# A change to a kernel

A Trainium2 kernel in Tile. Each change is traced through the code before it is run; then its result is given, and at the end why.

## The inputs

From the reference program:

~~~python
D_MODEL = 1024
BATCH = 1
SEQ = 256
DEPTH = 2
N_MEM = 256
NSA_HEADS = 8
NSA_KV_GROUPS = 2
NSA_HEAD_DIM = 64
NSA_CMP_LEN = 32
NSA_CMP_STRIDE = 16
NSA_CMP_HIDDEN = 256
NSA_SEL_LEN = 64
NSA_SEL_TOPK = 16
NSA_WINDOW = 512
NSA_Q_BLOCK = 64
NSA_Q_W = NSA_HEADS * NSA_HEAD_DIM
NSA_KV_W = NSA_KV_GROUPS * NSA_HEAD_DIM
RWKV_HEADS = 4
RWKV_HEAD_DIM = 64
RWKV_W = RWKV_HEADS * RWKV_HEAD_DIM
RWKV_DECAY_RANK = 64
RWKV_ICLR_RANK = 64
RWKV_GATE_RANK = 128
RWKV_LN_EPS = 64e-5
RWKV_SPLIT_SIZES = (RWKV_W, RWKV_W, RWKV_W, RWKV_DECAY_RANK, RWKV_ICLR_RANK, RWKV_GATE_RANK)
RWKV_SHIFT_W = 3 * RWKV_W + RWKV_DECAY_RANK + RWKV_ICLR_RANK + RWKV_GATE_RANK
S5_GROUPS = 16
S5_GROUP_WIDTH = 16
S5_STATE = 64
S5_W = S5_GROUPS * S5_GROUP_WIDTH
XA_HEADS = 4
XA_HEAD_DIM = 64
XA_W = XA_HEADS * XA_HEAD_DIM
D_FF = -(-8 * D_MODEL // (3 * 256)) * 256
IN_SPLIT_SIZES = (NSA_Q_W, 6 * NSA_KV_W, 3 * NSA_HEADS, RWKV_SHIFT_W, S5_W, 3 * D_MODEL)
ROPE_THETA = 10000.0
~~~

The reference program's inputs, by name, type and shape:

~~~text
x: float32 [1, 256, 1024]
mem: float32 [1, 256, 1024]
norm_gains: float32 [2, 6, 1024]
mem_norm: float32 [2, 1024]
w_in: float32 [2, 1024, 5656]
nsa_cmp_pos_k: float32 [2, 32, 64]
nsa_cmp_pos_v: float32 [2, 32, 64]
nsa_ck_w1: float32 [2, 2048, 256]
nsa_ck_w2: float32 [2, 256, 64]
nsa_cv_w1: float32 [2, 2048, 256]
nsa_cv_w2: float32 [2, 256, 64]
rwkv_mu: float32 [2, 1024]
rwkv_w0: float32 [2, 256]
rwkv_w2: float32 [2, 64, 256]
rwkv_a0: float32 [2, 256]
rwkv_a2: float32 [2, 64, 256]
rwkv_g2: float32 [2, 128, 256]
rwkv_k_k: float32 [2, 256]
rwkv_k_a: float32 [2, 256]
rwkv_r_k: float32 [2, 4, 64]
rwkv_ln_w: float32 [2, 256]
rwkv_ln_b: float32 [2, 256]
s5_lam_re: float32 [2, 16, 64]
s5_lam_im: float32 [2, 16, 64]
s5_log_dt: float32 [2, 16]
s5_b_re: float32 [2, 16, 64, 16]
s5_b_im: float32 [2, 16, 64, 16]
s5_c_re: float32 [2, 16, 16, 64]
s5_c_im: float32 [2, 16, 16, 64]
s5_d: float32 [2, 16, 16]
s5_w_glu: float32 [2, 256, 256]
w_up_nsa: float32 [2, 512, 1024]
w_up_rwkv: float32 [2, 256, 1024]
w_up_s5: float32 [2, 256, 1024]
w_out: float32 [2, 1024, 1024]
xa_w_q: float32 [2, 1024, 256]
xa_w_k: float32 [2, 1024, 256]
xa_w_v: float32 [2, 1024, 256]
xa_w_o: float32 [2, 256, 1024]
ffn_w_gate: float32 [2, 1024, 2816]
ffn_w_up: float32 [2, 1024, 2816]
ffn_w_down: float32 [2, 2816, 1024]
~~~

## The kernel

This version passes the check below. Parts that the changes do not touch are left out, as marked.

~~~python
import math
from contextlib import ExitStack
import numpy as np
import concourse.bass as bass
import concourse.tile as tile
from concourse import mybir
F = mybir.dt.float32
R = mybir.dt.float32r
I32 = mybir.dt.int32
AF = mybir.ActivationFunctionType
OP = mybir.AluOpType
AX = mybir.AxisListType
PSUM = bass.MemoryType.PSUM
L = 2
D = 1024
S = 256
P = 128
KT = D // P
DFF = 2816
NF = DFF // P
CDEC = math.exp(-0.5)
SCALE = 64 ** -0.5
NEG = -1e30
EPS = 1e-6
LN_EPS = 64e-5
CONST_COLS = {}
# ... lines 27 to 29 left out
    def add(name, a):
        a = np.asarray(a, np.float32).reshape(P, -1)
        CONST_COLS[name] = (sum(x.shape[1] for x in parts), a.shape[1])
        parts.append(a)
# ... lines 34 to 66 left out
def _cols(v):
    out = []
    for l in range(L):
        parts = []
        def add(name, a):
            COLS[name] = (sum(x.shape[1] for x in parts), a.shape[1])
            parts.append(a)
# ... lines 74 to 76 left out
        add("gm", col(v["mem_norm"][l]))
        add("mu", col(v["rwkv_mu"][l]))
        for n in ("w0", "a0", "k_k", "k_a", "ln_w", "ln_b"):
            add(n, col(v["rwkv_" + n][l]))
        add("r_k", col(v["rwkv_r_k"][l].reshape(-1)))
        add("lr", col(v["s5_lam_re"][l].reshape(-1)))
        add("li", col(v["s5_lam_im"][l].reshape(-1)))
        add("ldt", col(np.repeat(v["s5_log_dt"][l], 64)))
        add("s5d", col(v["s5_d"][l].reshape(-1)))
        add("posk", v["nsa_cmp_pos_k"][l].reshape(16, P).T)
        add("posv", v["nsa_cmp_pos_v"][l].reshape(16, P).T)
        out.append(np.concatenate(parts, 1))
    return np.ascontiguousarray(np.stack(out))
MATS = {}
def _mats(v):
    out = []
    for l in range(L):
        parts = []
        def add(name, a):
            a = a.reshape(P, -1)
            MATS[name] = (sum(x.shape[1] for x in parts), a.shape[1])
            parts.append(a)
        add("wa2", np.concatenate([v["rwkv_w2"][l], v["rwkv_a2"][l]], 0))
        add("g2", v["rwkv_g2"][l])
        add("ckw2", v["nsa_ck_w2"][l].reshape(2, P, 64).transpose(1, 0, 2))
        add("cvw2", v["nsa_cv_w2"][l].reshape(2, P, 64).transpose(1, 0, 2))
        for n in ("re", "im"):
            b = v["s5_b_" + n][l]
            B = np.zeros((4, 2, 16, 2, 2, 64), np.float32)
            C = np.zeros((2, 64, 8, 2, 16), np.float32)
            c = v["s5_c_" + n][l]
            for g in range(16):
                j, e = g // 2, g % 2
                B[j % 4, e, :, j // 4, e, :] = b[g].T
                C[e, :, j, e, :] = c[g].T
            add("B" + n, B.reshape(P, -1))
            add("C" + n, C.reshape(P, -1))
        add("glu", v["s5_w_glu"][l].reshape(2, P, 256).transpose(1, 0, 2))
        out.append(np.concatenate(parts, 1))
    return np.ascontiguousarray(np.stack(out))
def _ctiles(w):
    l, k, n = w.shape
    return w.reshape(l, k // P, P, n // P, P).transpose(0, 3, 2, 1, 4).reshape(l, n // P, P, k)
def _rows(w):
    l, k, n = w.shape
    return w.reshape(l, k // P, P, n).transpose(0, 2, 1, 3)
U = 1024
Z_ORDER = (6, 7, 2, 3, 0, 1, 4, 5, 8, 9)
KV2 = ((0, 3), (3, 6), (6, 8))
UNITS = {}
def _weights(v):
    parts = []
    def add(name, a):
        l, n, _, k = a.shape
        UNITS[name] = (sum(x.shape[1] for x in parts), n, k)
        if k < U:
            a = np.concatenate([a, np.zeros((l, n, P, U - k), a.dtype)], -1)
        parts.append(a)
    def rows(w, per):
        r = _rows(w)
        l, _, k, n = r.shape
# ... lines 138 to 145 stand in the diff
    add("kv2", r.reshape(L, P, 3, 840).transpose(0, 2, 1, 3))
    mg = _ctiles(w[:, :, o_mg:])
    add("mg", mg[:, 8:])
    un = v["w_up_nsa"].reshape(L, 2, 4, 64, D).transpose(0, 2, 1, 3, 4).reshape(L, 512, D)
    up = _ctiles(np.concatenate([un, v["w_up_rwkv"], v["w_up_s5"]], 1))
    add("up", np.stack([mg[:, :8], up], 2).reshape(L, 16, P, U))
# ... lines 152 to 160 stand in the diff
def layout(v):
    a = {"consts": CONSTS, "cols": _cols(v), "mats": _mats(v), "w": _weights(v)}
    a["x"] = v["x"].reshape(S, D)
    a["mem"] = v["mem"].reshape(S, D)
    a["gains"] = v["norm_gains"]
    a["w1"] = np.stack([_rows(v["nsa_ck_w1"]), _rows(v["nsa_cv_w1"])], 1)
    return {k: np.ascontiguousarray(x) for k, x in a.items()}
def body(tc, t, dbg):
    nc = tc.nc
    V, A, G, PE = nc.vector, nc.scalar, nc.gpsimd, nc.tensor
    V, A, G, PE = (WRAP(e) if WRAP else e for e in (V, A, G, PE))
    def phz(s):
        PHASE[0] = s
    ctx = ExitStack()
    const = ctx.enter_context(tc.tile_pool(name="const", bufs=1))
    wp = ctx.enter_context(tc.tile_pool(name="wp", bufs=2))
    ap = ctx.enter_context(tc.tile_pool(name="ap", bufs=1))
    pp = ctx.enter_context(tc.tile_pool(name="pp", bufs=1, space=PSUM))
    RAWS, AHEAD = 2, 3
    uid = [0]
    BUFS = {"tiny": 20, "b1": 8, "b2": 19, "b4": 6, "b8": 4}
    def nm(s):
        uid[0] += 1
        return f"{s}_{uid[0]}"
    def sb(shape, dt=F, tag=None, bufs=None):
        n = 1
        for s_ in shape[1:]:
            n *= s_
        if tag is None:
            for k_, w_ in (("tiny", 64), ("b1", 256), ("b2", 512), ("b4", 1024), ("b8", 2048)):
                if n <= w_:
                    tag = k_
                    break
            bufs = BUFS[tag]
        return ap.tile(list(shape), dt, tag=tag, name=nm(tag), bufs=bufs or 1)
    def ps(shape=(P, 512), tag="px", bufs=6, dt=F):
        return pp.tile(list(shape), dt, tag=tag, name=nm(tag), bufs=bufs)
    def dump(name, a):
        if name in dbg:
            nc.sync.dma_start(dbg[name], a)
    cst = const.tile([P, CONSTS.shape[1]], F, name="cst")
    nc.sync.dma_start(cst, t["consts"])
    C = {k_: cst[:, o:o + n] for k_, (o, n) in CONST_COLS.items()}
    ident = C["I"]
    def tr(out, in_):
        k = in_.shape[0]
        n = 1
        p0 = 0
        PE.transpose(out, in_, ident[:k, :k])
    def split(dst_h, dst_l, src):
        A.activation(dst_h, src, AF.Copy)
        V.tensor_sub(dst_l, src, dst_h.bitcast(F))
    def load_raw(src, n):
        raw = wp.tile([P, n], F, tag="raw", name=nm("raw"), bufs=RAWS)
        nc.sync.dma_start(raw, src)
        return raw
    class Weights:
        def __init__(self, order):
            self.todo = order
            self.ready = []
            self.raw = None
            self.n = 0
        def ahead(self, d):
            while self.n < len(self.todo) and len(self.ready) < d:
                l, u, k = self.todo[self.n]
                if self.raw is None:
                    two = self.n + 1 < len(self.todo) and self.todo[self.n + 1] == (l, u + 1, k)
                    raw = wp.tile([P, 2, U], F, tag="raw", name=nm("raw"), bufs=RAWS)
                    m = 2 if two else 1
                    nc.sync.dma_start(raw[:, :m, :k], t["w"][l, u:u + m, :, :k].rearrange("c p k -> p c k"))
                    src, self.raw = raw[:, 0, :k], raw[:, 1, :k] if two else None
                else:
                    src, self.raw = self.raw, None
                h = wp.tile([P, U], R, tag="wh", name=nm("wh"), bufs=AHEAD + 1)
                lo = wp.tile([P, U], R, tag="wl", name=nm("wl"), bufs=AHEAD + 1)
                split(h[:, :k], lo[:, :k], src)
                self.ready.append((h, lo))
# ... lines 238 to 243 left out
        def cols(self):
            return tuple(a.rearrange("p (a b) -> p a b", b=P) for a in self.get())
        def rows(self, per, n):
            h, lo = self.get()
            return [(h[:, q * n:(q + 1) * n], lo[:, q * n:(q + 1) * n]) for q in range(per)]
    def mm3(out, lh, ll, rh, rl, start, stop):
        PE.matmul(out, lh, rh, start=start, stop=False)
        PE.matmul(out, lh, rl, start=False, stop=False)
        PE.matmul(out, ll, rh, start=False, stop=stop)
    def wstat(out, w, xT, nk=KT, k0=0, start=True, stop=True):
        for k in range(nk):
            mm3(out, w[0][:, k0 + k, :], w[1][:, k0 + k, :], xT[0][:, k, :], xT[1][:, k, :],
                start and k == 0, stop and k == nk - 1)
    def rsqrt(h, n):
        i = sb([P, n], I32)
        V.tensor_scalar(i, h.bitcast(I32), 1, None, op0=OP.logical_shift_right)
        V.tensor_scalar(i, i, -1.0, -554214945.0, op0=OP.mult, op1=OP.add)
        y = i.bitcast(F)
        for it in range(3):
            q = sb([P, n])
            if n == 1:
                V.scalar_tensor_tensor(q, y, h, y, op0=OP.mult, op1=OP.mult)
            else:
                V.tensor_tensor(q, y, y, op=OP.mult)
                V.tensor_tensor(q, q, h, op=OP.mult)
            y2 = sb([P, n])
            V.scalar_tensor_tensor(y2, q, -1.5, y, op0=OP.add, op1=OP.mult)
            y = y2
        return y
    def rstd_of(sq, n=1, inv=1.0 / D, eps=EPS):
        h = sb([P, n])
        V.tensor_scalar(h, sq, 0.5 * inv, 0.5 * eps, op0=OP.mult, op1=OP.add)
        return rsqrt(h, n)
    def scaled(x):
        y = sb([P, D])
        a = sb([P, 1])
# ... lines 280 to 298 stand in the diff
            self.junk = sb([P, 512])
        def half(self, i, y):
            sl = slice(i * 512, (i + 1) * 512)
            A.activation(self.junk, y, AF.Square, accum_out=self.a[:, i:i + 1])
            V.tensor_mul(self.yg[:, sl], y, self.g[:, sl])
        def end(self):
            s1 = sb([P, 1])
            V.tensor_add(s1, self.a[:, 0:1], self.a[:, 1:2])
            r = rstd_of(s1)
            for i in range(2):
                sl = slice(i * 512, (i + 1) * 512)
                V.scalar_tensor_tensor(self.x[:, sl], self.yg[:, sl], r, self.x[:, sl], op0=OP.mult, op1=OP.add)
    def gain_row(l, n):
        g = sb([P, D])
        src = t["gains"][l, n]
        nc.scalar.dma_start(g, bass.AP(tensor=src.tensor, offset=src.offset, ap=[[0, P], [1, D]]))
        return g
    def gstt(out, a, sc, b, op0, op1):
        u = sb([P] + list(out.shape[1:]))
        G.tensor_scalar(u, a, sc, None, op0=op0)
        G.tensor_tensor(out, u, b, op=op1)
    def exp_small(x, n):
# ... lines 321 to 323 left out
        G.tensor_scalar(kf, xc, 1.4426950408889634, 12582912.0, op0=OP.mult, op1=OP.add)
# ... lines 325 to 335 left out
        ka, kb = k(), k()
        G.tensor_scalar(ka, kf, 0.5, 12582912.0, op0=OP.mult, op1=OP.add)
        G.tensor_scalar(ka, ka, -12582912.0, None, op0=OP.add)
        G.tensor_sub(kb, kf, ka)
        for z in (ka, kb):
# ... lines 341 to 344 left out
            G.tensor_mul(q2, q, i.bitcast(F))
            q = q2
        return q
    def params(l):
        cols = sb([P, t["cols"].shape[2]], F, "cols", 2)
        nc.scalar.dma_start(cols, t["cols"][l])
        mats = sb([P, t["mats"].shape[2]], F, "mats", 1)
        nc.scalar.dma_start(mats, t["mats"][l])
        c = {k_: cols[:, o:o + n] for k_, (o, n) in COLS.items()}
        m = {k_: mats[:, o:o + n] for k_, (o, n) in MATS.items()}
        return c, m
    def rwkv(st, c, m):
        half = sb([P, 8])
        V.tensor_scalar(half[:, 0:2], c["w0"], 0.5, None, op0=OP.mult)
        V.tensor_scalar(half[:, 2:4], c["a0"], 0.5, None, op0=OP.mult)
        V.tensor_scalar(half[:, 4:6], c["k_a"], 0.5, None, op0=OP.mult)
# ... lines 361 to 367 left out
        A.activation(sg, gl, AF.Tanh, scale=0.5)
        V.tensor_scalar(sg, sg, 1.0, 0.5, op0=OP.add, op1=OP.mult)
        yield
        pw, pa, pg = ps([P, 2, S]), ps([P, 2, S]), ps([P, 2, S])
# ... lines 372 to 385 left out
        V.tensor_scalar(sw, sw, 1.0, None, op0=OP.add)
# ... lines 387 to 395 left out
        A.activation(di, cs4, AF.Exp, scale=0.5 * CDEC)
# ... lines 397 to 413 left out
        rn = rsqrt(nv, 8)
        yield
        pt = ps([4, S])
# ... lines 417 to 424 left out
        kk = sb([P, 2, S])
# ... lines 426 to 432 left out
        ch = lambda a: a.rearrange("p j (c t) -> p j c t", t=64)
        V.scalar_tensor_tensor(ta, ta, 1.0, kk, op0=OP.add, op1=OP.mult)
# ... lines 435 to 461 left out
        def extra():
# ... lines 463 to 465 left out
            for src in (bt, kt_, v.rearrange("p j (c t) -> p j c t", t=64)):
                pt = ps([P, 2, 2, P])
# ... lines 468 to 494 left out
        for lv in range(6):
# ... lines 496 to 500 left out
            X = sb([P, 8, 64])
# ... lines 502 to 511 left out
            pq = ps([P, 2, 8, 32])
# ... lines 513 to 523 left out
        for _ in ex:
# ... lines 525 to 529 left out
        for cc in range(4):
# ... lines 531 to 536 left out
            rs = sb([P, 2, 64])
# ... lines 538 to 545 left out
            if cc < 3:
                pS = ps([P, 2, 64])
# ... lines 548 to 560 left out
            py = ps([P, 2, 64])
# ... lines 562 to 574 left out
        V.tensor_reduce(mn, ys, axis=AX.X, op=OP.add)
# ... lines 576 to 581 left out
        V.tensor_reduce(vr, y2, axis=AX.X, op=OP.add)
# ... lines 583 to 586 left out
        pt = ps([P, 2, S])
# ... lines 588 to 597 left out
        h, lo = sb([P, 2, S], R), sb([P, 2, S], R)
        split(h, lo, yo)
        st["yr"] = h, lo
    def s5_params(st, c, m):
# ... lines 602 to 608 left out
        th = tn()
        G.tensor_mul(th, c["li"], dt_)
        k = tn()
        G.tensor_scalar(k, th, 0.15915494309189535, 12582912.0, op0=OP.mult, op1=OP.add)
# ... lines 613 to 656 left out
        G.tensor_tensor(tmp, Ci, bcast(ci), op=OP.mult)
# ... lines 658 to 660 left out
        G.tensor_tensor(tmp, Cr, bcast(ci), op=OP.mult)
        G.tensor_tensor(tmp2, Ci, bcast(cr), op=OP.mult)
        gstt(CC[:, 2], tmp, -1.0, tmp2, op0=OP.mult, op1=OP.subtract)
        yield
        E0, W = sb([P, 2, 8, 32], F), sb([P, 2, 8, 8], F)
# ... lines 666 to 688 left out
        eng.tensor_tensor(u, x1, s_, op=OP.mult)
        eng.tensor_tensor(o0, o0, u, op=OP.subtract)
        eng.tensor_tensor(o1, x1, c_, op=OP.mult)
        eng.tensor_tensor(w, x0, s_, op=OP.mult)
        eng.tensor_tensor(o1, o1, w, op=OP.add)
    def s5(st, c, m):
# ... lines 695 to 697 left out
        def table(j):
            Ej = sb([P, 2, S])
            E0, W = E
# ... lines 701 to 708 left out
        u = st["u5"]
# ... lines 710 to 712 left out
        for j in range(8):
            q = slice(32 * (j % 4), 32 * (j % 4) + 32)
# ... lines 715 to 719 left out
            if j < 7:
                tables.append(table(j + 1))
# ... lines 722 to 729 left out
            mb = mag[:, j:j + 1].to_broadcast([P, S])
# ... lines 731 to 749 left out
        pg = ps([P, 2, S])
        glu = m["glu"].rearrange("p (k n) -> p k n", n=256)
        for J in range(2):
            for k in range(2):
                PE.matmul(pg[:, J], glu[:, k, J * P:(J + 1) * P], yg[:, k], start=k == 0, stop=k == 1)
        th = sb([P, 2, S])
        A.activation(th, pg, AF.Tanh, scale=0.25)
        V.scalar_tensor_tensor(th, th, 1.0, yg, op0=OP.add, op1=OP.mult)
        h, lo = sb([P, 2, S], R), sb([P, 2, S], R)
        A.activation(h, th, AF.Copy, scale=0.25)
        V.scalar_tensor_tensor(lo, th, 0.25, h.bitcast(F), op0=OP.mult, op1=OP.subtract)
        st["y5"] = h, lo
    def gelu2(x, shape):
        t1, t2 = sb(shape), sb(shape)
        A.activation(t1, x, AF.Square)
        V.tensor_scalar(t1, t1, 0.044715, 1.0, op0=OP.mult, op1=OP.add)
        V.tensor_mul(t1, t1, x)
        A.activation(t2, t1, AF.Tanh, scale=math.sqrt(2 / math.pi))
# ... lines 768 to 783 stand in the diff
                for wh, wl in W.rows(per, elems):
# ... lines 785 to 826 stand in the diff
                    V.tensor_copy(gt[g * 64:g * 64 + 64, 2 * i + cp].rearrange("p r b -> p (r b)"),
                                  ng[cp * 64:cp * 64 + 64, g * 12:g * 12 + 12])
        st["kr"], st["VS"], st["gt"] = kr, VS, gt
    def nsa(l, st, c, m):
        while "q" not in st:
            yield
        qu, qr = st["q"]
        qT, qrT = sb([P, 4, S]), sb([P, 4, S])
        for src, dst in ((qu, qT), (qr, qrT)):
            for r2 in range(2):
                pt = ps([P, 2, S])
                for rr in range(2):
                    for i in range(2):
                        tr(pt[:, rr, i * P:(i + 1) * P], src[i][:, 2 * r2 + rr].rearrange("p g d -> p (g d)"))
                A.activation(dst[:, 2 * r2:2 * r2 + 2], pt, AF.Copy)
                yield
        while "kvc" not in st:
# ... lines 844 to 846 left out
        for kv in range(2):
            pt = ps([P, S])
            for i in range(2):
                tr(pt[:, i * P:(i + 1) * P], kvc[i][:, kv])
# ... lines 851 to 853 left out
            for g in range(2):
                q = slice(g * 64, g * 64 + 64)
                T = sb([P, S])
                A.activation(T[0:64], pt[q], AF.Copy)
                V.tensor_copy(T[64:128, 0:255], pt[q, 1:256])
                src = bass.AP(tensor=T.tensor, offset=T.offset, ap=[T.ap[0], [2, 16], [16, 15]])
                V.tensor_tensor(FF[:, :, g, 0:15], src, pos[:, :, None].to_broadcast([P, 16, 15]), op=OP.add)
# ... lines 861 to 868 left out
        A.activation(H4.rearrange("p a b c -> p (a b c)"), ph_.rearrange("p a b -> p (a b)"), AF.Copy)
        yield
        phT = ps([P, 2, 2, 32])
        for kv in range(2):
            for ht in range(2):
                PE.matmul(phT[:, kv, ht], H4[:, kv, ht], C["I4"], start=True, stop=True)
# ... lines 875 to 896 left out
        kr, VS, gt = st["kr"], st["VS"], st["gt"]
        kT = sb([P, 2, S])
        pt = ps([P, 2, S])
# ... lines 900 to 904 left out
        pS = ps([P, 4, 4, 16])
        for ch in range(4):
# ... lines 907 to 913 left out
        mx = sb([P, 16])
        V.tensor_reduce(mx, Pc, axis=AX.X, op=OP.max)
        V.tensor_tensor(Pc, Pc, mx[:, :, None].to_broadcast([P, 16, 16]), op=OP.subtract)
        A.activation(Pc, Pc, AF.Exp)
        sm = sb([P, 16])
        V.tensor_reduce(sm, Pc, axis=AX.X, op=OP.add)
# ... lines 920 to 927 left out
        def scores(ch, br):
            nk = 64 * (ch + 1)
            PP = sb([P, 4, S])
            mx, sm = sb([P, 4]), sb([P, 4])
            for r2 in range(2):
                pS = ps([P, 2, S])
# ... lines 934 to 938 left out
                V.tensor_tensor(pS[:, :, nk - 64:nk], pS[:, :, nk - 64:nk],
                                C["cau"][:, None, :].to_broadcast([P, 2, 64]), op=OP.add)
                V.tensor_reduce(mx[:, 2 * r2:2 * r2 + 2], pS[:, :, 0:nk], axis=AX.X, op=OP.max)
                V.tensor_scalar(mx[:, 2 * r2:2 * r2 + 2], mx[:, 2 * r2:2 * r2 + 2], -SCALE, None, op0=OP.mult)
                for rr in range(2):
                    r = 2 * r2 + rr
                    A.activation(PP[:, r, 0:nk], pS[:, rr, 0:nk], AF.Exp, scale=SCALE, bias=mx[:, r:r + 1],
                                 accum_out=sm[:, r:r + 1])
            V.reciprocal(sm, sm)
            V.tensor_mul(sm, sm, gt[:, ch, :, 1 + br])
            for r in range(4):
                V.tensor_scalar(PP[:, r, 0:nk], PP[:, r, 0:nk], sm[:, r:r + 1], None, op0=OP.mult)
            return PP
        steps = [(ch, br) for ch in range(4) for br in range(2)]
# ... lines 953 to 955 left out
        py = None
        for n, (ch, br) in enumerate(steps):
# ... lines 958 to 960 left out
            nk = 64 * (ch + 1)
            nb = (nk + P - 1) // P
            if br == 0:
                pc_ = ps([16, 4, P])
                for r in range(4):
                    tr(pc_[:, r], Pc[:, ch * 4 + r])
                PcT = sb([16, 4, P])
                A.activation(PcT, pc_, AF.Copy)
            pTs = []
            for kb in range(nb):
                w = min(P, nk - kb * P)
                pt = ps([P, 4, P])
                for r in range(4):
                    tr(pt[0:w, r], PP[:, r, kb * P:kb * P + w])
                pT = sb([P, 4, P])
                if kb == 0:
                    A.activation(pT[0:w], pt[0:w], AF.Copy)
                else:
                    V.tensor_copy(pT[0:w], pt[0:w])
                pTs.append((w, pT))
            yield
            if br == 0:
                py = ps([P, 4, 64], tag="mm", bufs=2)
                for g in range(2):
                    q = slice(g * 64, g * 64 + 64)
                    PE.matmul(py[q], vc[0:15, q], PcT[0:15, :, q], start=True, stop=False)
            for kb, (w, pT) in enumerate(pTs):
                for g in range(2):
                    q = slice(g * 64, g * 64 + 64)
                    PE.matmul(py[q], VS[0:w, kb, br, q], pT[0:w, :, q], start=False, stop=br == 1 and kb == nb - 1)
            if br == 1:
                sl = slice(ch * 64, ch * 64 + 64)
                A.activation(y_h[:, :, sl], py, AF.Copy)
                V.tensor_sub(y_l[:, :, sl], py, y_h[:, :, sl].bitcast(F))
            yield
        st["yn"] = y_h, y_l
    order = []
    def units(l, *names):
        for n in names:
# ... lines 1000 to 1009 stand in the diff
    def drive(main, sides):
        sides = list(sides)
        live = True
        while live or sides:
            if live:
                live = next(main, "end") != "end"
            for s_ in list(sides):
                PHASE[0] = s_.__name__
# ... lines 1018 to 1024 stand in the diff
        omu = sb([P, 8])
        V.tensor_scalar(omu, c["mu"], -1.0, 1.0, op0=OP.mult, op1=OP.add)
        for n, i in enumerate(Z_ORDER):
            phz("z")
# ... lines 1029 to 1042 stand in the diff
        def gate(i):
            w = W.cols()
            pm = ps([P, S], tag="mm", bufs=2)
            for hf in range(2):
                phz("mg")
                wstat(pm, (w[0][:, 4 * hf:4 * hf + 4], w[1][:, 4 * hf:4 * hf + 4]),
# ... lines 1049 to 1055 stand in the diff
        st["mt"] = mh, ml
        for i in range(8):
            yield from gate(i)
            w = W.cols()
            acc = []
            for b, k0, nk, y in ((1, 4, 2, "yr"), (2, 6, 2, "y5"), (0, 0, 4, "yn")):
                while y not in st:
                    yield
                phz("up")
                pm = ps([P, S], tag="mm", bufs=2)
                wstat(pm, w, st[y], nk, k0)
                o = sb([P, S])
                V.scalar_tensor_tensor(o, th[8 * b + i], 1.0, pm, op0=OP.add, op1=OP.mult)
                acc.append(o)
            V.tensor_add(acc[0], acc[0], acc[1])
            V.tensor_add(acc[0], acc[0], acc[2])
            A.activation(mh[:, i], acc[0], AF.Copy, scale=0.5)
# ... lines 1073 to 1084 stand in the diff
            pm = ps([P, S], tag="mm", bufs=2)
            wstat(pm, W.cols(), mT)
            A.activation(kx[:, j], pm, AF.Copy)
        vx = sb([P, 2, S], F, "kvx", 2)
        pv = [ps(tag="mm", bufs=2) for _ in range(2)]
        k = 0
        for u in range(2):
            for wh, wl in W.rows(4, 256):
                for i in range(2):
                    sl = slice(i * P, (i + 1) * P)
                    mm3(pv[i][:, :256], mT[0][:, k, sl], mT[1][:, k, sl], wh, wl, k == 0, k == KT - 1)
                k += 1
        for i in range(2):
            A.activation(vx[:, i], pv[i][:, :256], AF.Copy)
        return kx, vx
    xt = []
    for i in range(2):
        x_ = sb([P, D], F, "x", 2)
        nc.sync.dma_start(x_, t["x"][i * P:(i + 1) * P])
        xt.append(x_)
    c, m = params(0)
# ... lines 1106 to 1114 stand in the diff
            mT = mem_norm(c)
        phz(f"wout_{l}")
# ... lines 1117 to 1221 stand in the diff
            st = {"nz": 0}
# ... lines 1223 to 1228 stand in the diff
        po = [Post(xt[i], g) for i in range(2)]
        LAST = 4
        held = []
        for k in range(NF):
            w = W.rows(1, D)[0]
            if k % 2 == 0:
                ah, al = sb([P, 2, S], R), sb([P, 2, S], R)
                split(ah, al, fa[k // 2])
            held.append((k, w, ah, al))
# ... lines 1238 to 1243 stand in the diff
                        for i in grp:
                            sl = slice(i * P, (i + 1) * P)
                            mm3(yps[i][hf], h_[:, k_ % 2, sl], l_[:, k_ % 2, sl], wh[:, cs_], wl[:, cs_],
                                k_ == 0, k_ == NF - 1)
# ... lines 1248 to 1261 stand in the diff
DEBUG = {}
WRAP = None
PHASE = [""]
def kernel(**inputs):
    import concourse.bacc as bacc
    from concourse.bass_utils import run_bass_kernel_spmd
    nc = bacc.Bacc("TRN2", target_bir_lowering=False, num_devices=1)
    arrays = layout({k: np.asarray(v) for k, v in inputs.items()})
    t = {k: nc.dram_tensor("in_" + k, a.shape, mybir.dt.from_np(a.dtype), kind="ExternalInput").ap()
         for k, a in arrays.items()}
    t["out"] = nc.dram_tensor("out_0_dram", (S, D), F, kind="ExternalOutput").ap()
    dbg = {k: nc.dram_tensor("dbg_" + k, s, F, kind="ExternalOutput").ap() for k, s in DEBUG.items()}
    with tile.TileContext(nc) as tc:
        body(tc, t, dbg)
    r = run_bass_kernel_spmd(nc, [{"in_" + k: a for k, a in arrays.items()}], core_ids=[0])
    return r.results[0]["out_0_dram"].reshape(1, S, D)
~~~

## The check

Each version is built for the chip and then run in the instruction-level simulator with its race detector on. The run must end, and the outputs must be finite and agree with the reference within bounds. A version can fail by a data race, a semaphore race, a deadlock, NaN or inf, wrong values, a read of memory that it has not written, or a refusal by the build. The simulator fills memory that was never written with NaN and refuses most reads of bytes that still belong to an earlier tile. Tile gives a tile its slot at its first write; tiles of one tag take their slots in the order in which the code first writes them, while other ready work may be reordered; a deadlock over slots is found when the kernel is built.

## Change 1, to the kernel above

~~~diff
--- before.py
+++ after.py
@@ -138,8 +138,8 @@
         return r.reshape(l, P, k // per, per * n).transpose(0, 2, 1, 3)
     w = v["w_in"]
     o_kv, o_ng, o_rw, o_s5, o_mg = 512, 1280, 1304, 2328, 2584
+    add("q", rows(w[:, :, :512], 2))
     add("rs", _ctiles(w[:, :, o_rw:o_mg])[:, list(Z_ORDER)])
-    add("q", rows(w[:, :, :512], 2))
     add("kv1", rows(w[:, :, 512:1024], 2))
     r = _rows(w[:, :, 1024:1304])
     r = np.concatenate([r, np.zeros((L, P, 1, 280), r.dtype)], 2)
@@ -152,9 +152,11 @@
     add("wo", np.concatenate([rows(v["w_out"][:, :, :512], 2), rows(v["w_out"][:, :, 512:], 2)], 1))
     add("xk", _ctiles(v["xa_w_k"]))
     add("xv", rows(v["xa_w_v"], 4))
-    add("xq", _ctiles(v["xa_w_q"]))
+    add("xq", rows(v["xa_w_q"], 4))
     add("xo", rows(v["xa_w_o"], 1))
-    add("gu", np.stack([_ctiles(v["ffn_w_gate"]), _ctiles(v["ffn_w_up"])], 2).reshape(L, 2 * NF, P, U))
+    fg, fu = v["ffn_w_gate"], v["ffn_w_up"]
+    add("guf", rows(np.concatenate([fg[:, :, :256], fu[:, :, :256]], 2), 2))
+    add("gu", np.stack([_ctiles(fg[:, :, 256:]), _ctiles(fu[:, :, 256:])], 2).reshape(L, 2 * NF - 4, P, U))
     add("wd", v["ffn_w_down"].reshape(L, NF, P, D))
     a = np.concatenate(parts, 1)
     return a
@@ -280,19 +282,35 @@
         A.activation(y, x, AF.Square, accum_out=a)
         V.tensor_scalar(y, x, rstd_of(a), None, op0=OP.mult)
         return y
-    def normT(xs, g):
-        h = sb([P, KT, S], R)
-        lo = sb([P, KT, S], R)
-        for k in range(0, KT, 2):
-            pt = ps([P, 2, S])
-            for kk in range(2):
-                for i in range(2):
-                    tr(pt[:, kk, i * P:(i + 1) * P], xs[i][:, (k + kk) * P:(k + kk + 1) * P])
-            for kk in range(2):
-                A.activation(h[:, k + kk, :], pt[:, kk, :], AF.Copy, scale=g[:, k + kk:k + kk + 1])
-                V.scalar_tensor_tensor(lo[:, k + kk, :], pt[:, kk, :], g[:, k + kk:k + kk + 1],
-                                       h[:, k + kk, :].bitcast(F), op0=OP.mult, op1=OP.subtract)
-        return h, lo
+    class NormT:
+        def __init__(self, g):
+            self.g = g
+            self.h, self.l = sb([P, KT, S], R), sb([P, KT, S], R)
+            self.hl = self.h, self.l
+            self.r = [None, None]
+        def tile(self, i, x):
+            sl = slice(i * P, (i + 1) * P)
+            g = self.g
+            for k in range(0, KT, 4):
+                pt = ps([P, 4, P])
+                for kk in range(4):
+                    tr(pt[:, kk], x[:, (k + kk) * P:(k + kk + 1) * P])
+                for kk in range(4):
+                    n = k + kk
+                    A.activation(self.h[:, n, sl], pt[:, kk], AF.Copy, scale=g[:, n:n + 1])
+                    V.scalar_tensor_tensor(self.l[:, n, sl], pt[:, kk], g[:, n:n + 1],
+                                           self.h[:, n, sl].bitcast(F), op0=OP.mult, op1=OP.subtract)
+        def stat(self, i, x):
+            a = sb([P, 1])
+            A.activation(sb([P, D]), x, AF.Square, accum_out=a)
+            self.r[i] = sb([P, 1], F, "rstd", 6)
+            V.tensor_copy(self.r[i], rstd_of(a))
+        def row(self):
+            pt = ps([P, S])
+            for i in range(2):
+                PE.matmul(pt[:, i * P:(i + 1) * P], self.r[i].to_broadcast([P, P]), ident, start=True, stop=True)
+            self.R = sb([P, S], F, "row", 1)
+            A.activation(self.R, pt, AF.Copy)
     class Post:
         def __init__(self, x, g):
             self.x, self.g, self.yg, self.a = x, g, sb([P, D]), sb([P, 2])
@@ -768,16 +786,37 @@
         o = sb(shape)
         V.scalar_tensor_tensor(o, t2, 1.0, x, op0=OP.add, op1=OP.mult)
         return o
-    def rope(src, n, cc, ss, view):
-        a, b = sb([P, n, 64]), sb([P, n, 64])
-        V.tensor_tensor(a, src, cc[:, None, :].to_broadcast([P, n, 64]), op=OP.mult)
-        V.tensor_tensor(b[:, :, 0:32], src[:, :, 32:64], ss[:, None, 0:32].to_broadcast([P, n, 32]), op=OP.mult)
-        V.tensor_tensor(b[:, :, 32:64], src[:, :, 0:32], ss[:, None, 32:64].to_broadcast([P, n, 32]), op=OP.mult)
-        V.tensor_tensor(view, a, b, op=OP.add)
-    def qkv(st, hT):
-        cc = C["cc"].rearrange("p (i d) -> p i d", i=2)
-        ss = C["ss"].rearrange("p (i d) -> p i d", i=2)
-        def rows(n, cnt, per, elems):
+    def rope(src, shape, cc, ss, view):
+        a, b = sb([P] + shape + [64]), sb([P] + shape + [64])
+        w = lambda t_, n: t_[(slice(None),) + (None,) * len(shape)].to_broadcast([P] + shape + [n])
+        G.tensor_tensor(a, src, w(cc, 64), op=OP.mult)
+        G.tensor_tensor(b[..., 0:32], src[..., 32:64], w(ss[:, 0:32], 32), op=OP.mult)
+        G.tensor_tensor(b[..., 32:64], src[..., 0:32], w(ss[:, 32:64], 32), op=OP.mult)
+        G.tensor_tensor(view, a, b, op=OP.add)
+    def rope_tables():
+        return (C[n].rearrange("p (i d) -> p i d", i=2) for n in ("cc", "ss"))
+    def q_part(st, nT):
+        cc, ss = rope_tables()
+        w = [x_ for u in range(4) for x_ in W.rows(2, 512)]
+        qu, qr = [], []
+        for i in range(2):
+            phz("qkv")
+            pq = ps(tag="mm", bufs=2)
+            sl = slice(i * P, (i + 1) * P)
+            for k in range(KT):
+                mm3(pq, nT.h[:, k, sl], nT.l[:, k, sl], *w[k], k == 0, k == KT - 1)
+            a, b = sb([P, 4, 2, 64]), sb([P, 4, 2, 64])
+            src = pq.rearrange("p (g r d) -> p g r d", g=2, d=64)
+            for g in range(2):
+                A.activation(a[:, :, g, :], src[:, g], AF.Copy, scale=nT.r[i])
+            rope(a, [4, 2], cc[:, i], ss[:, i], b)
+            qu.append(a)
+            qr.append(b)
+            yield
+        st["q"] = qu, qr
+    def kv_part(st, nT):
+        cc, ss = rope_tables()
+        def rows(cnt, per, elems):
             pq = [ps(tag="mm", bufs=2), ps(tag="mm", bufs=2)]
             k = 0
             for u in range(cnt):
@@ -785,42 +824,35 @@
                     if k < KT:
                         for i in range(2):
                             sl = slice(i * P, (i + 1) * P)
-                            mm3(pq[i][:, :elems], hT[0][:, k, sl], hT[1][:, k, sl], wh, wl, k == 0, k == KT - 1)
+                            mm3(pq[i][:, :elems], nT.h[:, k, sl], nT.l[:, k, sl], wh, wl, k == 0, k == KT - 1)
                     k += 1
                 yield pq
-        for pq in rows("q", 4, 2, 512):
-            yield
-        qu, qr = [], []
-        for i in range(2):
-            a, b = sb([P, 4, 2, 64]), sb([P, 4, 2, 64])
-            src = pq[i].rearrange("p (g r d) -> p g r d", g=2, d=64)
-            for g in range(2):
-                A.activation(a[:, :, g, :], src[:, g], AF.Copy)
-                rope(src[:, g], 4, cc[:, i], ss[:, i], b[:, :, g, :])
-            qu.append(a)
-            qr.append(b)
-        st["q"] = qu, qr
-        for pk in rows("kv1", 4, 2, 512):
+        for pk in rows(4, 2, 512):
             yield
         kvc, kr = [], []
         VS = sb([P, 2, 2, P])
         for i in range(2):
             a = sb([P, 2, P])
-            A.activation(a, pk[i][:, 0:256], AF.Copy)
+            A.activation(a, pk[i][:, 0:256], AF.Copy, scale=nT.r[i])
             kvc.append(a)
             b = sb([P, 2, 2, 64])
-            rope(pk[i][:, 256:384].rearrange("p (g d) -> p g d", d=64), 2, cc[:, i], ss[:, i], b[:, 0])
+            k_ = sb([P, 2, 64])
+            A.activation(k_, pk[i][:, 256:384], AF.Copy, scale=nT.r[i])
+            rope(k_, [2], cc[:, i], ss[:, i], b[:, 0])
             kr.append(b)
-            A.activation(VS[:, i, 0, :], pk[i][:, 384:512], AF.Copy)
+            A.activation(VS[:, i, 0, :], pk[i][:, 384:512], AF.Copy, scale=nT.r[i])
         st["kvc"] = kvc
-        for pk in rows("kv2", 3, 3, 280):
+        for pk in rows(3, 3, 280):
             yield
         gt = sb([P, 4, 4, 3])
         for i in range(2):
-            rope(pk[i][:, 0:128].rearrange("p (g d) -> p g d", d=64), 2, cc[:, i], ss[:, i], kr[i][:, 1])
-            A.activation(VS[:, i, 1, :], pk[i][:, 128:256], AF.Copy)
+            k_ = sb([P, 2, 64])
+            A.activation(k_, pk[i][:, 0:128], AF.Copy, scale=nT.r[i])
+            rope(k_, [2], cc[:, i], ss[:, i], kr[i][:, 1])
+            A.activation(VS[:, i, 1, :], pk[i][:, 128:256], AF.Copy, scale=nT.r[i])
             ng = sb([P, 24])
-            A.activation(ng, pk[i][:, 256:280], AF.Tanh, scale=0.5)
+            V.tensor_scalar(ng, pk[i][:, 256:280], nT.r[i], 0.5, op0=OP.mult, op1=OP.mult)
+            A.activation(ng, ng, AF.Tanh)
             V.tensor_scalar(ng, ng, 1.0, 0.5, op0=OP.add, op1=OP.mult)
             for g in range(2):
                 for cp in range(2):
@@ -1000,10 +1032,10 @@
             o, cnt, k = UNITS[n]
             order.extend((l, o + i, k) for i in range(cnt))
     for l in range(L):
-        units(l, "rs", "q", "kv1", "kv2", "mg", "up", "wo")
+        units(l, "q", "rs", "kv1", "kv2", "mg", "up", "wo")
         if l == 0:
             units(l, "xk", "xv")
-        units(l, "xq", "xo", "gu", "wd")
+        units(l, "xq", "xo", "guf", "gu", "wd")
         if l + 1 < L:
             units(l + 1, "xk", "xv")
     W = Weights(order)
@@ -1018,7 +1050,11 @@
                 if next(s_, "end") == "end":
                     sides.remove(s_)
             PHASE[0] = "main"
-    def mixer_main(l, st, hT, c):
+    def mixer_main(l, st, nT, c):
+        hT = nT.hl
+        yield from q_part(st, nT)
+        nT.row()
+        Rb = nT.R
         z = sb([P, 8, S])
         u5 = sb([P, 2, S])
         st["z"], st["u5"] = z, u5
@@ -1029,14 +1065,16 @@
             pm = ps([P, S], tag="mm", bufs=2)
             wstat(pm, W.cols(), hT)
             if i < 8:
-                A.activation(z[:, i], pm, AF.Copy, scale=omu[:, i:i + 1])
-                V.scalar_tensor_tensor(z[:, i, 1:], pm[:, 0:S - 1], c["mu"][:, i:i + 1], z[:, i, 1:],
+                zr = sb([P, S])
+                V.tensor_mul(zr, pm, Rb)
+                A.activation(z[:, i], zr, AF.Copy, scale=omu[:, i:i + 1])
+                V.scalar_tensor_tensor(z[:, i, 1:], zr[:, 0:S - 1], c["mu"][:, i:i + 1], z[:, i, 1:],
                                        op0=OP.mult, op1=OP.add)
             else:
-                A.activation(u5[:, i - 8], pm, AF.Copy)
+                V.tensor_mul(u5[:, i - 8], pm, Rb)
             st["nz"] = n + 1
             yield
-        for _ in qkv(st, hT):
+        for _ in kv_part(st, nT):
             yield
             phz("qkv")
         th = {}
@@ -1049,7 +1087,12 @@
                       (hT[0][:, 4 * hf:4 * hf + 4], hT[1][:, 4 * hf:4 * hf + 4]), 4, 0, hf == 0, hf == 1)
                 yield
             th[i] = sb([P, S], F, "th", 17)
-            A.activation(th[i], pm, AF.Tanh, scale=0.5)
+            if i < 8:
+                V.tensor_mul(th[i], pm, Rb)
+            else:
+                A.activation(th[i], pm, AF.Copy)
+                G.tensor_tensor(th[i], th[i], Rb, op=OP.mult)
+            A.activation(th[i], th[i], AF.Tanh, scale=0.5)
         for i in range(16):
             yield from gate(8 + i)
         mh, ml = sb([P, KT, S], R), sb([P, KT, S], R)
@@ -1073,12 +1116,12 @@
             V.scalar_tensor_tensor(ml[:, i], acc[0], 0.5, mh[:, i].bitcast(F), op0=OP.mult, op1=OP.subtract)
             yield
     def mem_norm(c):
-        memt = []
+        nT = NormT(c["gm"])
         for i in range(2):
             x_ = sb([P, D])
             nc.sync.dma_start(x_, t["mem"][i * P:(i + 1) * P])
-            memt.append(scaled(x_))
-        return normT(memt, c["gm"])
+            nT.tile(i, scaled(x_))
+        return nT.hl
     def mem_kv(mT):
         kx = sb([P, 2, S], F, "kvx", 2)
         for j in range(2):
@@ -1106,9 +1149,12 @@
     st = {"nz": 0}
     kvx = None
     phz("norm0_0")
-    hT = normT([scaled(x_) for x_ in xt], c["g0"])
+    nT = NormT(c["g0"])
+    for i in range(2):
+        nT.tile(i, xt[i])
+        nT.stat(i, xt[i])
     for l in range(L):
-        drive(mixer_main(l, st, hT, c), (rwkv(st, c, m), s5(st, c, m), nsa(l, st, c, m)))
+        drive(mixer_main(l, st, nT, c), (rwkv(st, c, m), s5(st, c, m), nsa(l, st, c, m)))
         mh, ml = st["mt"]
         phz(f"mem_{l}")
         if l == 0:
@@ -1117,105 +1163,131 @@
         g = gain_row(l, 1)
         yps = [[ps() for _ in range(2)] for _ in range(2)]
         po = [Post(xt[i], g) for i in range(2)]
-        for hf in range(2):
-            us = [w for u in range(4) for w in W.rows(2, 512)] if hf else None
-            for i in range(2) if hf else (None,):
-                for k in range(KT):
-                    if not hf:
-                        if k % 2 == 0:
-                            us = W.rows(2, 512)
-                        wh, wl = us[k % 2]
-                    else:
-                        wh, wl = us[k]
-                    for ii in range(2) if i is None else (i,):
-                        sl = slice(ii * P, (ii + 1) * P)
-                        mm3(yps[ii][hf], mh[:, k, sl], ml[:, k, sl], wh, wl, k == 0, k == KT - 1)
-                for ii in range(2) if i is None else (i,):
-                    po[ii].half(hf, yps[ii][hf])
-                if hf:
-                    po[i].end()
-        xs = [scaled(x_) for x_ in xt]
+        nT = NormT(c["g2"])
+        for k in range(KT):
+            if k % 2 == 0:
+                us = W.rows(2, 512)
+            wh, wl = us[k % 2]
+            for i in range(2):
+                sl = slice(i * P, (i + 1) * P)
+                mm3(yps[i][0], mh[:, k, sl], ml[:, k, sl], wh, wl, k == 0, k == KT - 1)
         for i in range(2):
-            dump(f"x1_{l}_{i}", xt[i])
+            po[i].half(0, yps[i][0])
+        us = [w for u in range(4) for w in W.rows(2, 512)]
+        for i in range(2):
+            phz(f"wout_{l}")
+            sl = slice(i * P, (i + 1) * P)
+            for k in range(KT):
+                mm3(yps[i][1], mh[:, k, sl], ml[:, k, sl], *us[k], k == 0, k == KT - 1)
+            po[i].half(1, yps[i][1])
+            po[i].end()
+            phz(f"norm2_{l}")
+            nT.tile(i, xt[i])
+            nT.stat(i, xt[i])
         if l == 0:
             phz(f"mem_{l}")
             kvx = mem_kv(mT)
         kx, vx = kvx
-        phz(f"norm2_{l}")
-        hT = normT(xs, c["g2"])
-        phz(f"xa_{l}")
-        qx = sb([P, 2, S])
-        for j in range(2):
-            pm = ps([P, S], tag="mm", bufs=2)
-            wstat(pm, W.cols(), hT)
-            A.activation(qx[:, j], pm, AF.Copy)
-        oh, ol = sb([P, 2, S], R), sb([P, 2, S], R)
-        PXs = []
-        for j in range(2):
+        g = gain_row(l, 3)
+        wq = [x_ for u in range(2) for x_ in W.rows(4, 256)]
+        wo = [W.rows(1, D)[0] for _ in range(2)]
+        n4 = NormT(c["g4"])
+        for i in range(2):
+            phz(f"xa_{l}")
+            sl = slice(i * P, (i + 1) * P)
+            r = nT.r[i]
+            pq = ps([P, 256], tag="mm", bufs=2)
+            for k in range(KT):
+                mm3(pq, nT.h[:, k, sl], nT.l[:, k, sl], *wq[k], k == 0, k == KT - 1)
+            qx = sb([P, 2, P])
+            A.activation(qx, pq, AF.Copy)
+            pt = ps([P, 2, P])
+            for j in range(2):
+                tr(pt[:, j], qx[:, j])
+            qT = sb([P, 2, P])
+            A.activation(qT, pt, AF.Copy)
+            rn = sb([P, 2])
+            V.tensor_scalar(rn[:, 0:1], r, SCALE, None, op0=OP.mult)
+            V.tensor_scalar(rn[:, 1:2], r, -SCALE, None, op0=OP.mult)
             PX = sb([P, 4, S])
-            sm = sb([P, 4])
-            for c2 in range(2):
-                pS = ps([P, 2, S])
-                for cc_ in range(2):
-                    ch = 2 * c2 + cc_
-                    for hp in range(2):
-                        q = slice(hp * 64, hp * 64 + 64)
-                        PE.matmul(pS[q, cc_], qx[q, j, ch * 64:ch * 64 + 64], kx[q, j], start=True, stop=True)
-                mx = sb([P, 2])
-                V.tensor_reduce(mx, pS, axis=AX.X, op=OP.max)
-                V.tensor_scalar(mx, mx, -SCALE, None, op0=OP.mult)
-                for cc_ in range(2):
-                    ch = 2 * c2 + cc_
-                    A.activation(PX[:, ch], pS[:, cc_], AF.Exp, scale=SCALE, bias=mx[:, cc_:cc_ + 1],
-                                 accum_out=sm[:, ch:ch + 1])
+            sm, mx = sb([P, 4]), sb([P, 4])
+            pS = [ps([P, 2, S]) for _ in range(2)]
+            for j in range(2):
+                for hp in range(2):
+                    q = slice(hp * 64, hp * 64 + 64)
+                    PE.matmul(pS[hp][:, j], qT[q, j], kx[q, j], start=True, stop=True)
+            for hp in range(2):
+                mj = mx[:, 2 * hp:2 * hp + 2]
+                V.tensor_reduce(mj, pS[hp], axis=AX.X, op=OP.max)
+                V.tensor_scalar(mj, mj, rn[:, 1:2], None, op0=OP.mult)
+                for j in range(2):
+                    n = 2 * hp + j
+                    A.activation(PX[:, n], pS[hp][:, j], AF.Exp, scale=rn[:, 0:1], bias=mx[:, n:n + 1],
+                                 accum_out=sm[:, n:n + 1])
             V.reciprocal(sm, sm)
-            for ch in range(4):
-                V.tensor_scalar(PX[:, ch], PX[:, ch], sm[:, ch:ch + 1], None, op0=OP.mult)
-            PXs.append(PX)
-        for j in range(2):
-            py = ps([P, 4, 64])
+            for h in range(4):
+                V.tensor_scalar(PX[:, h], PX[:, h], sm[:, h:h + 1], None, op0=OP.mult)
+            py = ps([P, 2, P])
+            pTs = []
             for kb in range(2):
                 pt = ps([P, 4, P])
-                for ch in range(4):
-                    tr(pt[:, ch], PXs[j][:, ch, kb * P:(kb + 1) * P])
+                for h in range(4):
+                    tr(pt[:, h], PX[:, h, kb * P:(kb + 1) * P])
                 pT = sb([P, 4, P])
                 if kb == 0:
                     A.activation(pT, pt, AF.Copy)
                 else:
                     V.tensor_copy(pT, pt)
-                for hp in range(2):
-                    q = slice(hp * 64, hp * 64 + 64)
-                    hd = (2 * j + hp) * 64
-                    PE.matmul(py[q], vx[:, kb, hd:hd + 64], pT[:, :, q], start=kb == 0, stop=kb == 1)
-            split(oh[:, j], ol[:, j], py.rearrange("p a b -> p (a b)"))
-        g = gain_row(l, 3)
-        yps = [[ps() for _ in range(2)] for _ in range(2)]
-        po = [Post(xt[i], g) for i in range(2)]
-        wo = [W.rows(1, D)[0] for _ in range(2)]
-        for i in range(2):
-            sl = slice(i * P, (i + 1) * P)
+                pTs.append(pT)
+            for j in range(2):
+                for kb in range(2):
+                    for hp in range(2):
+                        h = (2 * j + hp) * 64
+                        PE.matmul(py[hp * 64:hp * 64 + 64, j], vx[:, kb, h:h + 64], pTs[kb][:, 2 * hp + j],
+                                  start=kb == 0, stop=kb == 1)
+            oh, ol = sb([P, 2, P], R), sb([P, 2, P], R)
+            split(oh, ol, py)
+            po = Post(xt[i], g)
             for hf in range(2):
                 cs_ = slice(hf * 512, (hf + 1) * 512)
+                yp = ps()
                 for k, (wh, wl) in enumerate(wo):
-                    mm3(yps[i][hf], oh[:, k, sl], ol[:, k, sl], wh[:, cs_], wl[:, cs_], k == 0, k == 1)
-                po[i].half(hf, yps[i][hf])
-            po[i].end()
-        xs = [scaled(x_) for x_ in xt]
+                    mm3(yp, oh[:, k], ol[:, k], wh[:, cs_], wl[:, cs_], k == 0, k == 1)
+                po.half(hf, yp)
+            po.end()
+            phz(f"norm4_{l}")
+            n4.tile(i, xt[i])
+            n4.stat(i, xt[i])
+        nT = n4
+        hT = nT.hl
+        fa = [sb([P, 2, S])]
+        wf = [x_ for u in range(4) for x_ in W.rows(2, 512)]
         for i in range(2):
-            dump(f"x2_{l}_{i}", xt[i])
-        phz(f"norm4_{l}")
-        hT = normT(xs, c["g4"])
-        phz(f"ffn_{l}")
-        fa = []
-        for i in range(NF):
+            phz(f"ffn_{l}")
+            sl = slice(i * P, (i + 1) * P)
+            pg = ps(tag="mm", bufs=2)
+            for k in range(KT):
+                mm3(pg, nT.h[:, k, sl], nT.l[:, k, sl], *wf[k], k == 0, k == KT - 1)
+            s_ = sb([P, 256])
+            A.activation(s_, pg[:, 0:256], AF.Silu, scale=nT.r[i])
+            V.scalar_tensor_tensor(s_, pg[:, 256:512], nT.r[i], s_, op0=OP.mult, op1=OP.mult)
+            pt = ps([P, 2, P])
+            for j in range(2):
+                tr(pt[:, j], s_[:, j * P:(j + 1) * P])
+            A.activation(fa[0][:, :, sl], pt, AF.Copy)
+        nT.row()
+        Rb2 = nT.R[:, None, :].to_broadcast([P, 2, S])
+        for i in range(2, NF):
             pgu = ps([P, 2, S], tag="mm", bufs=2)
             for b in range(2):
                 wstat(pgu[:, b], W.cols(), hT)
             if i % 2 == 0:
                 fa.append(sb([P, 2, S]))
             s_ = fa[-1][:, i % 2]
-            A.activation(s_, pgu[:, 0], AF.Silu)
-            V.tensor_mul(s_, s_, pgu[:, 1])
+            tg = sb([P, 2, S])
+            V.tensor_tensor(tg, pgu, Rb2, op=OP.mult)
+            A.activation(s_, tg[:, 0], AF.Silu)
+            G.tensor_tensor(s_, s_, tg[:, 1], op=OP.mult)
         phz(f"mem_{l}")
         if l + 1 < L:
             c, m = params(l + 1)
@@ -1223,6 +1295,7 @@
             for _ in s5_params(st, c, m):
                 pass
             mT = mem_norm(c)
+            nT = NormT(c["g0"])
         phz(f"down_{l}")
         g = gain_row(l, 5)
         yps = [[ps() for _ in range(2)] for _ in range(2)]
@@ -1238,6 +1311,7 @@
             if NF - LAST <= k < NF - 1:
                 continue
             for grp in ((0, 1),) if k < NF - 1 else ((0,), (1,)):
+                phz(f"down_{l}")
                 for hf in range(2):
                     cs_ = slice(hf * 512, (hf + 1) * 512)
                     for k_, (wh, wl), h_, l_ in held:
@@ -1248,14 +1322,16 @@
                     if k == NF - 1:
                         po[grp[0]].half(hf, yps[grp[0]][hf])
                 if k == NF - 1:
-                    po[grp[0]].end()
+                    i = grp[0]
+                    po[i].end()
+                    if l + 1 < L:
+                        phz(f"norm0_{l+1}")
+                        nT.tile(i, xt[i])
+                        nT.stat(i, xt[i])
             held = []
         if l + 1 < L:
             phz(f"mem_{l}")
-            xs = [scaled(x_) for x_ in xt]
             kvx = mem_kv(mT)
-            phz(f"norm0_{l+1}")
-            hT = normT(xs, c["g0"])
     for i in range(2):
         nc.sync.dma_start(t["out"][i * P:(i + 1) * P], xt[i])
     ctx.close()
~~~

### Trace

1. Hunks in order.
 - `_weights`: "q" moves before "rs"; "xq" becomes row units; "guf" holds the first 256 gate and up columns; "gu" shrinks to 2*NF-4 units.
 - `normT` becomes class `NormT` (b8 tiles h and l, tag "rstd" with 6, tag "row" with 1, px banks).
 - `rope` moves to G; `qkv` splits into `q_part` and `kv_part`.
 - `units` reorders; `mixer_main` runs `q_part` first, then `nT.row()`, and scales z, u5 and th by Rb.
 - `mem_norm` uses `NormT`.
 - wout, cross attention and the FFN head go token tile by token tile; the down loop normalises early.

2. Weight order. "q" has 4 units of 1024, then "rs" 10. `order` reads q, rs, kv1, kv2, and consumption is `q_part` (4 gets), z loop, `kv_part`, so it matches. "xq" is [1024,256], per 4: 2 units, read by `W.rows(4, 256)` twice, giving 8 pairs. "guf" is [1024,512], per 2: 4 units, giving 8 pairs. "gu" is 20 column tiles of each matrix, 40 units; the loop i=2..21 with b=0,1 takes 40, gate then up. The order after wo is xk, xv (l=0), xq, xo, guf, gu, wd, as the code consumes them. Indices agree.

3. Held weight units. Tags wh and wl have AHEAD+1 = 4 slots. `q_part` holds 4, `wq` plus `wo` hold 2+2 = 4, `wf` holds 4. Can a fifth split block them? It waits for a slot whose last readers are matmuls on units already split, and those matmuls need no later unit. No cycle.

4. b8, 4 slots. At l=0 in wout: mh, ml, mT.h and mT.l are live when `nT.tile(i, xt[i])` for i=0 first writes nT.h. That makes 6 names on 4 slots. Is it a cycle? mT lasts until `mem_kv`, later. mh and ml end at `mm3(yps[i][1], mh[:, k, sl], ...)` for i=1, which stands after nT.tile(0) in the code but does not read nT. It needs a px slot. First writes in px run yps[0][0], yps[1][0], yps[0][1], pt, pt, yps[1][1]: six of six. So PE can run the i=1 matmuls while the copies into nT.h wait; mh and ml free, and nT takes their slots. The cycle does not form.

5. Further b8. n4.h and n4.l are written at i=0 while nT is needed for i=1: 2+2, with mT freed by `mem_kv`. In the down loop mT' takes 2 and the new nT 2, with n4 released after the gu matmuls. The next mixer holds hT and z, then mh and ml, besides any b8 tile of the left-out lines; mh and ml take slots that z and such tiles free, and z's readers need neither. Four slots suffice.

6. px in the down loop. yps take 4, first written at early k; nT.tile(0) uses 2 pt. Those pts drain into nT.h, whose slot is free by step 5. Closed.

7. Tags "rstd" and "row". At most g2's pair and g4's pair are live, 4 of 6. "row" is rewritten in the FFN after the gates' last reads of Rb; those are earlier and independent of the new row.

8. `row()`: lhsT is r broadcast along m, rhs is ident, so out[m,n] = r[n]. Both are fp32 in SBUF; the output is 128 columns at two places in one bank, each with `start=True, stop=True`. The second start clears bits but not data, as the Trainium skill's PSUM page states for `first_mm`, so the first half stands.

9. Algebra. h is now x*g without rstd. z: `zr = pm*Rb` per token precedes the shift by one, so the shifted column carries its own token's rstd. q, kv and VS take `scale=nT.r[i]` by partition, ng takes `nT.r[i]` as a pointer scalar by partition, and partitions are tokens there. th takes Rb and then tanh at 0.5. FFN: the Silu argument and the up product are each scaled once, in both the wf and gu paths. Values agree.

10. Cross attention. pS[hp][:, j] = qT[q,j] by kx[q,j] is head 2j+hp, stored at n = 2hp+j. r is positive, so max times -SCALE*r is the right bias. pTs[kb][:, 2*hp+j] meets vx columns (2j+hp)*64. Is py's accumulation cut? py's two j groups share one bank; j is the outer loop, so j=0 ends at kb=1 before j=1's start clears the bits. hp=0 and hp=1 lie in different quadrants. The row tiles hp=0 and hp=1 of the scores write separate tiles pS[0] and pS[1], so the bank rule for row tiles on the Trainium skill's PSUM page is respected.

11. Engine legality. Each new G operand is in SBUF: `rope` gets a or k_, th is copied by A first, and `s_` and `tg[:, 1]` are SBUF. V operations with pm or pgu have one PSUM input. ng reads pk with a pointer scalar and an immediate. Gains are read from cols of the right layer: NormT(c["g0"]) follows params(l+1).

12. `mixer_main` now yields inside `q_part` before `st["z"], st["u5"] = z, u5`. Could a side read a missing key? `drive` then steps rwkv and s5. s5 has `u = st["u5"]` and rwkv must take z; whether a yield on nz comes before them lies in left-out lines (361-367, 695-712). Printed lines show `st["nz"]` counting as the handshake, with {"nz": 0} set beforehand, but the wait itself is unseen. This stays open and the verdict does not rest on it.

13. FFN head: fa[0][:, :, sl] is written for both token halves, so all 512 columns exist before `split(ah, al, fa[0])`. b2 holds 11 fa tiles, plus tg, of 19. b4 (6) sees g, two yg and the `sb([P, D])` of `stat` in wout; in attention, g, PX, yg and the `sb([P, D])` of `stat`. Earlier qT and qrT take two b4 slots sooner; the other b4 users of rwkv are left out, but nsa held them before too.

14. Space: about 1 KiB for "row" and a little for "rstd"; the printed tags sum to roughly 195 KiB plus the consts, against 208 KiB.

15. Weighing: no fault is certain. The riskiest printed access is the first write of nT.h while mh, ml and mT fill b8; it is closed by the i=1 matmuls on mh, which need nothing from nT. The unseen handshake of step 12 is the remaining doubt. The forecast is that the version passes.

Verdict before the run: it passes the check (chance of passing: 77 in 100).

### Result

The version passed the check.

## Why change 1 passed

A near version failed with a data race:

~~~text
PsumBankConflict: PSUM bank conflict (core 0): PE WRITE(px_885_4347) and the earlier PE WRITE(px_885_4347) both use PSUM bank 4, partitions 0-31, and nothing orders them: the earlier instruction is PE instruction #2168 and engine PE is only synchronized with PE instructions through #2163. PSUM collision: two Tensor Engine matmuls from different row tiles (stationary operands at SBUF partitions 0 and 64, tiling mode 64x128) write the same PSUM bank quadrant (partitions 0-127 and 0-127) without ordering. The PE array runs different row tiles of one tiling mode concurrently; on trn2 this is NRT error 1004 (PSUM_COLLISION) at 4 or more fp32 columns per matmul and silently wrong sums at 1-2 colum [cut]
~~~

From that version to this one:

~~~diff
--- before.py
+++ after.py
@@ -1212,20 +1212,22 @@
             PX = sb([P, 4, S])
             sm, mx = sb([P, 4]), sb([P, 4])
+            pS = [ps([P, 2, S]) for _ in range(2)]
             for j in range(2):
-                pS = ps([P, 2, S])
                 for hp in range(2):
                     q = slice(hp * 64, hp * 64 + 64)
-                    PE.matmul(pS[:, hp], qT[q, j], kx[q, j], start=True, stop=True)
-                mj = mx[:, 2 * j:2 * j + 2]
-                V.tensor_reduce(mj, pS, axis=AX.X, op=OP.max)
+                    PE.matmul(pS[hp][:, j], qT[q, j], kx[q, j], start=True, stop=True)
+            for hp in range(2):
+                mj = mx[:, 2 * hp:2 * hp + 2]
+                V.tensor_reduce(mj, pS[hp], axis=AX.X, op=OP.max)
                 V.tensor_scalar(mj, mj, rn[:, 1:2], None, op0=OP.mult)
-                for hp in range(2):
-                    h = 2 * j + hp
-                    A.activation(PX[:, h], pS[:, hp], AF.Exp, scale=rn[:, 0:1], bias=mx[:, h:h + 1],
-                                 accum_out=sm[:, h:h + 1])
+                for j in range(2):
+                    n = 2 * hp + j
+                    A.activation(PX[:, n], pS[hp][:, j], AF.Exp, scale=rn[:, 0:1], bias=mx[:, n:n + 1],
+                                 accum_out=sm[:, n:n + 1])
             V.reciprocal(sm, sm)
             for h in range(4):
                 V.tensor_scalar(PX[:, h], PX[:, h], sm[:, h:h + 1], None, op0=OP.mult)
             py = ps([P, 2, P])
+            pTs = []
             for kb in range(2):
                 pt = ps([P, 4, P])
@@ -1237,8 +1239,10 @@
                 else:
                     V.tensor_copy(pT, pt)
-                for j in range(2):
+                pTs.append(pT)
+            for j in range(2):
+                for kb in range(2):
                     for hp in range(2):
-                        h = 2 * j + hp
-                        PE.matmul(py[hp * 64:hp * 64 + 64, j], vx[:, kb, h * 64:h * 64 + 64], pT[:, h],
+                        h = (2 * j + hp) * 64
+                        PE.matmul(py[hp * 64:hp * 64 + 64, j], vx[:, kb, h:h + 64], pTs[kb][:, 2 * hp + j],
                                   start=kb == 0, stop=kb == 1)
             oh, ol = sb([P, 2, P], R), sb([P, 2, P], R)
~~~

The likeliest break was the cross-attention scores. Each head there contracts over 64 partitions, `q = slice(hp * 64, hp * 64 + 64)`, so hp=0 and hp=1 are different row tiles, and each writes all 128 output partitions.

In the near version both went to one tile: `PE.matmul(pS[:, hp], qT[q, j], kx[q, j], ...)`. A `[P, 2, S]` fp32 tile is 2 KiB per partition, exactly one bank. The message names that pair: stationary operands at partitions 0 and 64, bank 4, nothing ordering them.

This version allocates `pS = [ps([P, 2, S]) for _ in range(2)]` and writes `PE.matmul(pS[hp][:, j], ...)`. A bank now receives only one row tile; j=0 and j=1 share a bank but also the same operand partitions. The deciding rule, that different row tiles of one tiling mode may not write one PSUM bank and quadrant at the same time, is in the message and in the Trainium skill's PSUM page.

The second differing place, `py`, now has j outside kb. Each accumulation group therefore ends before the next group's start clears the has-written bits of that bank and quadrant. With kb outside, j=1's start would have cleared j=0's bits. The near run stopped at the conflict, so wrong values from that order were not run.

On a chip. No chip run of this version is shown, and a pass in the simulator leaves that open.

The trace in hindsight. Step 10 decided it: it names the two score tiles and the j-outer order of `py`. Step 4 holds at "That makes 6 names on 4 slots": at l=0 `mT = mem_norm(c)` stands before wout and `kvx = mem_kv(mT)` after it, so mh, ml, mT's pair and nT's pair are six tiles on four slots. Its px count of six, four `yps` and two transposes, is right. Step 12 rested on left-out lines; the pass settles that no side read a missing key on this run. The slot doubts of steps 4 to 6 and the unfinished space sum of step 14 are settled too, since the build succeeded.

To carry over. When heads at different 64-partition bases are multiplied separately, check that their outputs go to different PSUM banks or quadrants, or are ordered, and that accumulation groups sharing a bank and quadrant run one after another.
